# A change to a kernel

A Trainium2 kernel in Tile. Each change is traced through the code before it is run; then its result is given, and at the end why.

## The inputs

From the reference program:

~~~python
D_MODEL = 1024
BATCH = 1
SEQ = 1024
DEPTH = 1
HEAD_DIM = 64
N_HEADS = D_MODEL // HEAD_DIM
N_KV_HEADS = N_HEADS // 4
ATTN_WIDTH = N_HEADS * HEAD_DIM
KV_WIDTH = N_KV_HEADS * HEAD_DIM
WINDOW = 128
BLOCK = 128
ROT_DIM = HEAD_DIM // 4
ROPE_THETA = 500000.0
RNN_WIDTH = D_MODEL
RNN_BLOCK_WIDTH = 256
RNN_N_BLOCKS = RNN_WIDTH // RNN_BLOCK_WIDTH
LRU_C = 8.0
CONV_WIDTH = 4
NORM_EPS = 1e-6
SPLIT_SIZES = (ATTN_WIDTH, KV_WIDTH, KV_WIDTH, ATTN_WIDTH,
               RNN_WIDTH, RNN_WIDTH,
               D_MODEL, D_MODEL)
IN_WIDTH = sum(SPLIT_SIZES)
SPLIT_POINTS = tuple(int(v) for v in np.cumsum(SPLIT_SIZES)[:-1])
kernel_name = "hybrid_swa_sink_rglru_gated_block"
_drawn_inputs = setup_inputs
def setup_inputs(seed: int = 0) -> dict:
    key = jax.random.key(seed)
    ks = jax.random.split(key, 20)
    f32 = jnp.float32
    nrm = lambda k, shape, scale: jax.random.normal(k, shape, f32) * scale
    s = jax.nn.sigmoid(jnp.zeros(()))
    del s
    a_c = jax.random.uniform(ks[12], (DEPTH, RNN_WIDTH), f32, 0.9, 0.999)
    a_base = a_c ** (1.0 / LRU_C)
    lam = jnp.log(a_base) - jnp.log1p(-a_base)
    return {
        "x": nrm(ks[0], (BATCH, SEQ, D_MODEL), 1.0),
        "c": nrm(ks[1], (BATCH, D_MODEL), 1.0),
        "positions": jnp.broadcast_to(jnp.arange(SEQ, dtype=jnp.int32), (BATCH, SEQ)),
        "w_ada": nrm(ks[2], (DEPTH, D_MODEL, 3 * D_MODEL), 0.1 * D_MODEL ** -0.5),
        "b_ada": nrm(ks[3], (DEPTH, 3 * D_MODEL), 0.01),
        "norm_g": 1.0 + nrm(ks[4], (DEPTH, D_MODEL), 0.02),
        "w_in": nrm(ks[5], (DEPTH, D_MODEL, IN_WIDTH), D_MODEL ** -0.5),
        "attn_sinks": nrm(ks[6], (DEPTH, N_HEADS), 0.5),
        "conv_w": nrm(ks[7], (DEPTH, CONV_WIDTH, RNN_WIDTH), CONV_WIDTH ** -0.5),
        "conv_b": nrm(ks[8], (DEPTH, RNN_WIDTH), 0.01),
        "rg_wa": nrm(ks[9], (DEPTH, RNN_N_BLOCKS, RNN_BLOCK_WIDTH, RNN_BLOCK_WIDTH), RNN_BLOCK_WIDTH ** -0.5),
        "rg_ba": nrm(ks[10], (DEPTH, RNN_WIDTH), 0.01),
        "rg_wx": nrm(ks[11], (DEPTH, RNN_N_BLOCKS, RNN_BLOCK_WIDTH, RNN_BLOCK_WIDTH), RNN_BLOCK_WIDTH ** -0.5),
        "rg_bx": nrm(ks[13], (DEPTH, RNN_WIDTH), 0.01),
        "rg_lambda": lam,
        "w_attn_proj": nrm(ks[14], (DEPTH, ATTN_WIDTH, D_MODEL), ATTN_WIDTH ** -0.5),
        "w_rnn_proj": nrm(ks[15], (DEPTH, RNN_WIDTH, D_MODEL), RNN_WIDTH ** -0.5),
        "w_out": nrm(ks[16], (DEPTH, D_MODEL, D_MODEL), D_MODEL ** -0.5),
        "final_g": 1.0 + nrm(ks[17], (D_MODEL,), 0.02),
    }
def setup_inputs(seed=0):
    import zlib
    import numpy as np
    out = dict(_drawn_inputs(seed))
    spreads = {}
    factors = {'b_ada': 8.0,
     'norm_g': 8.0,
     'attn_sinks': 64.0,
     'conv_b': 200.0,
     'rg_wa': 64.0,
     'rg_ba': 64.0,
     'rg_wx': 5.856,
     'rg_bx': 200.0,
     'rg_lambda': 42.784,
     'w_attn_proj': 8.0,
     'final_g': 25.71}
    for name, (base, spread) in spreads.items():
        noise = np.random.default_rng([zlib.crc32(name.encode()), seed]).standard_normal(out[name].shape)
        drawn = base * np.exp(spread * noise) if base else spread * noise
        out[name] = __import__('jax').numpy.asarray(drawn.astype(out[name].dtype))
    for name, factor in factors.items():
        out[name] = (out[name] * factor).astype(out[name].dtype)
    return out
~~~

## The kernel

This version passes the check below. Parts that the changes do not touch are left out, as marked.

~~~python
import math
from contextlib import ExitStack, nullcontext
from itertools import chain
import numpy as np
import concourse.bass as bass
import concourse.tile as tile
from concourse import mybir
from concourse.masks import make_identity
from concourse._compat import with_exitstack
F32 = mybir.dt.float32
F32R = mybir.dt.float32r
U32 = mybir.dt.uint32
# ... lines 13 to 18 left out
P = 128
S = 1024
D = 1024
KC = 8
HALF = 512
# ... lines 24 to 28 left out
PK_BG, PK_BSH, PK_BSC, PK_NG, PK_CW, PK_CB, PK_BA, PK_BX, PK_LAM = (
# ... lines 30 to 39 left out
SL = [slice(0, HALF), slice(HALF, S)]
@with_exitstack
def tile_hybrid_block(ctx, tc, x, x_t, pk, rows, posr, posi, c_row, w_ss, w_gate, w_main, w_v,
                      w_g, w_ap, w_rp, w_out, out):
    nc = tc.nc
    V, A, G, T = nc.vector, nc.scalar, nc.gpsimd, nc.tensor
    def dma(dst, src, eng=nc.sync):
        dst, src = (a.bitcast(F32) if a.dtype == F32R else a for a in (dst, src))
        return eng.dma_start(dst, src)
# ... lines 49 to 52 left out
    def pool(st, name, bufs=1, **kw):
        return st.enter_context(tc.tile_pool(name=name, bufs=bufs, reuse_waits="tile", **kw))
    const = ctx.enter_context(tc.tile_pool(name="const", bufs=1))
# ... lines 56 to 58 left out
    wp = w_ctx.enter_context(tc.tile_pool(name="wp", bufs=1, side="right"))
    pb_ctx = ExitStack()
    pb = pb_ctx.enter_context(tc.tile_pool(name="pb", bufs=1, space=PSUM, side="right"))
    bk = [pb.tile([P, HALF], F32, name=f"bk{i}")[:] for i in range(4)]
# ... lines 63 to 65 left out
    ident = const.tile([P, P], F32, name="ident")
    rbig = const.tile([P, S], BF16, name="rbig")
    gate_bc = const.tile([P, 2, HALF], F32, name="gate_bc")
# ... lines 69 to 71 left out
    def load_half(src):
        t = wp.tile([P, HALF], F32, tag="r", name="r", bufs=6)
        dma(t[:] if len(src.shape) == 2 else t[:].rearrange("p (a t) -> p a t", a=2), src)
        return t[:]
    def slot():
        return (wp.tile([P, HALF], F32R, tag="wh", name="wh", bufs=5),
                wp.tile([P, HALF], F32R, tag="wl", name="wl", bufs=5))
    def cast(dst, src, scale=1.0):
        if scale == 1.0:
            A.copy(dst[0][:], src)
        else:
            A.activation(dst[0][:], src, AF.Copy, scale=scale)
    def rest(dst, src, scale=1.0):
        if scale == 1.0:
            V.tensor_tensor(out=dst[1][:], in0=src, in1=f32(dst[0][:]), op=ALU.subtract)
        else:
            V.scalar_tensor_tensor(out=dst[1][:], in0=src, scalar=scale, in1=f32(dst[0][:]),
                                   op0=ALU.mult, op1=ALU.subtract)
    def split(dst, src, scale=1.0):
        cast(dst, src, scale)
        rest(dst, src, scale)
        return dst
    def load_w(src, scale=1.0):
        t = [load_half(src[:, SL[i]]) for i in range(2)]
        return [split(slot(), t[i], scale) for i in range(2)]
# ... lines 97 to 111 left out
    wq_d = [tc.dram_tile([P, 7, HALF], F32, name=f"wq_d{c}") for c in range(4)]
# ... lines 113 to 119 left out
    for kc in range(KC):
        for lst, nm in ((hh, "hh"), (hl, "hl")):
            if kc < 4:
                a = hba.tile([P, HALF], F32R, name=f"{nm}a{kc}")
                b = b12.tile([P, HALF], F32R, name=f"{nm}b{kc}")
# ... lines 125 to 134 left out
    def mm_k(ps, w, kc, terms="hl", xh=hh, xl=hl, first=0, last=KC - 1):
# ... lines 136 to 141 left out
        for ww, xx in prods:
            for hf in range(2):
                mm = T.matmul(ps[hf], ww, xx[kc][hf],
# ... lines 145 to 152 left out
    order.enter_context(tc.manual_schedule(engines={ET.PE, ET.Activation, ET.DVE, ET.Pool,
                                                    ET.SP}))
    starts = []
    with ExitStack() as st:
        sp = pool(st, "start", side="right")
        first = [tuple(sp.tile([P, HALF], F32R, name=f"{n}0{i}") for n in ("wh", "wl"))
# ... lines 159 to 197 left out
        make_identity(nc, ident)
# ... lines 199 to 202 left out
        for hf in range(2):
            T.matmul(bk[2 + hf], one[0:1, :], c_row_t[:, SL[hf]], start=True, stop=True)
            A.copy(c_bc[:, SL[hf]], bk[2 + hf])
        def warm(n):
            for _ in range(n):
                T.transpose(bk[2][:, 0:P], one[:], ident[:])
        warm(40)
        def modulate(kc, a):
# ... lines 211 to 218 left out
            elif a:
                A.activation(gsc[:, kc:kc + 1], mods[:, 8 + kc:9 + kc], AF.Identity,
                             scale=pcol(PK_NG, kc), bias=pcol(PK_NG, kc))
        def tiny(name, n=64):
            return sp.tile([P, n], F32, name=name)
        def square(i):
            junk = sp.tile([P, D], BF16, tag="junk", name="junk")
            A.activation(junk[:], xt[i], AF.Square, accum_out=rr[:, i:i + 1])
# ... lines 227 to 231 left out
        def angles():
# ... lines 233 to 262 left out
            cons = [_split_const(u) for _, u in pieces]
            def weighted(name, which):
                t = tiny(name)
                for i, (piece, unit) in enumerate(pieces):
# ... lines 267 to 308 left out
        def table():
            A.activation(csn[:, 0:2, :].rearrange("p a t -> p (a t)"), trf, AF.Sin)
            G.tensor_scalar(out=csn[:, 2, :], in0=csn[:, 1, :], scalar1=-1.0, scalar2=None,
                            op0=ALU.mult)
            for a in range(3):
                dma(cs_d[a * 8:(a + 1) * 8, :].rearrange("f (b t) -> (f b) t", b=16),
                    csn[:, a, :], G)
            dma(cs4_d, cs_d.unsqueeze(1).to_broadcast([24, 4, S]), G)
        def root_of(hf):
            r1 = rr[:, 4 * hf:4 * hf + 4]
            A.activation(r1, r1, AF.Sqrt, scale=1.0 / D, bias=eps[:])
# ... lines 320 to 322 left out
        def scale(i, eng):
            o, r1 = xt[i][:, 0:2 * P], rr[:, i:i + 1]
            if eng is A:
                A.activation(o, o, AF.Copy, scale=r1)
# ... lines 327 to 329 left out
        def turn(kc, hf):
            for j in range(4):
                T.transpose(raw[kc][:, j * P:(j + 1) * P],
                            xt[4 * hf + j][:, kc * P:(kc + 1) * P], ident[:])
        def spread(hf, ps):
            for j in range(4):
                T.transpose(ps[:, j * P:(j + 1) * P],
                            rr[:, 4 * hf + j:4 * hf + j + 1].to_broadcast([P, P]), ident[:])
            A.copy(r_bc[:, SL[hf]], ps)
        def norm(kc):
            V.tensor_tensor(out=xT[kc][:], in0=xT[kc][:], in1=r_bc[:], op=ALU.mult)
        def high(kc, hf):
            A.activation(hh[kc][hf], xT[kc][:, SL[hf]] if kc else raw[0], AF.Identity,
                         scale=gsc[:, kc:kc + 1], bias=mods[:, kc:kc + 1])
        def affine(kc, hf=None):
            dst = xT[kc][:] if hf is None else xT[kc][:, SL[hf]]
            A.activation(dst, dst if hf is None else raw[0], AF.Identity,
                         scale=gsc[:, kc:kc + 1], bias=mods[:, kc:kc + 1])
        def low(kc, hfs=(0, 1)):
# ... lines 349 to 352 left out
        def cast_w(i, h):
            W0[i, h] = first[i] if h else slot()
# ... lines 355 to 361 left out
        def some(n):
            for _ in zip(range(n), steps):
                pass
        def terms_of(kc, hf, accs, terms):
            for i in accs:
                w, ps = starts[i]
                h_, l_ = w[kc // 4]
                cs = slice(kc % 4 * P, (kc % 4 + 1) * P)
                for ww, xs in ((h_, hh), (l_, hh), (h_, hl)):
                    if (xs is hl) == (terms == "l"):
                        T.matmul(ps[hf], ww[:, cs], xs[kc][hf],
                                 start=(kc == 0 and ww is h_ and xs is hh), stop=False)
        some(16)
        square(0)
# ... lines 376 to 379 left out
        square(2)
        some(99)
        square(3)
        root_of(0)
        invert(0)
        for i in range(4):
            scale(i, V)
# ... lines 387 to 401 left out
        A.copy(xT[1][:, SL[0]], raw[1])
        terms_of(0, 0, range(4), "h")
        def unread(n):
            for _ in range(n):
                T.matmul(raw[0], starts[0][0][0][0][:, 0:P], hh[0][0], start=True, stop=True)
        unread(6)
        square(4)
# ... lines 409 to 413 left out
        square(7)
        root_of(1)
        invert(1)
        for i in range(4, 8):
            scale(i, V if i < 6 else A)
# ... lines 419 to 424 left out
        A.copy(xT[1][:, SL[1]], raw[1])
# ... lines 426 to 438 left out
        for kc in range(1, KC):
# ... lines 440 to 443 left out
            else:
                affine(kc)
                for hf in range(2):
                    A.copy(hh[kc][hf], xT[kc][:, SL[hf]])
# ... lines 448 to 483 left out
            if kc in (5, 6, 7):
                for i in ((0,), (1,), (2, 3))[kc - 5]:
                    wv.append(slot())
# ... lines 487 to 500 left out
        V.tensor_tensor(out=b11, in0=b11, in1=b12_, op=ALU.subtract)
        V.tensor_tensor(out=b12_, in0=b12_, in1=b22, op=ALU.subtract)
        V.tensor_tensor(out=b22, in0=b22, in1=b11, op=ALU.add)
        V.tensor_tensor(out=b21, in0=b21, in1=b22, op=ALU.subtract)
    def operand(t):
        A.copy(nh[t][:], xT[t][:])
    def operand_low(t):
        nl[t] = hx.tile([P, S], F32R, tag="X", name="nl")
        V.tensor_tensor(out=nl[t][:], in0=xT[t][:], in1=f32(nh[t][:]), op=ALU.subtract)
# ... lines 510 to 517 left out
    G.memset(ctab[64:128, :], 1.0)
    W["mle"] = const.tile([P, 64], U32, name="mle")
    mf = rpp.tile([P, HALF], F32, tag="rh", name="mf", bufs=2)[:, :P]
    G.memset(mf[:, 0:64], 1.0)
    for e in range(2):
        o = mf[64 * e:64 * e + 64, 0:64]
        G.affine_select(out=o, in_=o, pattern=[[-1, 64]], compare_op=ALU.is_ge, fill=0.0, base=0,
                        channel_multiplier=1)
    G.tensor_copy(W["mle"][:], mf[:, 0:64])
    zero = rpp.tile([P, HALF], F32, tag="rl", name="zero", bufs=2)
    G.memset(zero[:, :2 * P], 0.0)
    for b in range(2):
        dma(ctab[b * 32:(b + 1) * 32, :], cs4_d[0:8].rearrange("f j t -> (f j) t"), G)
    dma(stab[0:32, :], cs4_d[16:24].rearrange("f j t -> (f j) t"), G)
    dma(stab[32:64, :], cs4_d[8:16].rearrange("f j t -> (f j) t"), G)
    for g in range(NG):
        dma(vs_d[g][:, 0:2, :], zero[0:64, :2 * P].rearrange("p (i c) -> p i c", i=2), G)
    def blk(w=HALF):
        return stp.tile([P, HALF], F32, tag="c", name="c", bufs=5)[:, :w]
    def rope_a(src, th, dst):
        t = {}
        def f1():
            t["sw"], t["ra"] = blk(), blk()
            V.tensor_tensor(out=t["ra"], in0=src(), in1=ctab[:, SL[th]], op=ALU.mult)
            A.copy(t["sw"][0:32, :], src()[32:64, :])
            A.copy(t["sw"][32:64, :], src()[0:32, :])
# ... lines 544 to 547 left out
        return [("AD", 1.16, 0.69, f1), ("D", 0, 1.38, f2)] + rope_b(
            lambda: t["ra"], th, dst, 0)
    def rope_b(src, th, dst, r0=P):
        t = {}
        def f1():
            t["h"] = rpp.tile([P, HALF], F32R, tag="rh", name="rhi", bufs=2)
            A.copy(t["h"][:], src())
        def f2():
            t["l"] = rpp.tile([P, HALF], F32R, tag="rl", name="rlo", bufs=2)
            V.tensor_tensor(out=t["l"][:], in0=src(), in1=f32(t["h"][:]), op=ALU.subtract)
            for n_, r in ("h", r0), ("l", r0 + 2 * P):
                if len(dst.shape) == 2:
                    dma(dst[r:r + P, SL[th]], t[n_][:])
                else:
                    dma(dst[8 * th:8 * th + 8, r:r + P, :].rearrange("x p q -> p x q"),
                        t[n_][:].rearrange("p (x q) -> p x q", q=64), G)
# ... lines 564 to 575 left out
    waiting = [], [], []
    def background(d):
        for n, todo in enumerate(waiting * 3):
# ... lines 579 to 588 left out
    def slots(d):
        t = []
        def f():
            t.append(W["slot"])
            return W["slot"] >= t[0] + d
        return f
    def at_slot(t, *steps):
        for i, st_ in enumerate(steps):
            for one in st_ if isinstance(st_, list) else [st_]:
                fixed.setdefault(t + i, []).append(one)
    def ahead(t, *steps):
        for i, st_ in enumerate(steps):
            fixed.setdefault(t + i, [])[:0] = st_ if isinstance(st_, list) else [st_]
    SLOT, GATE = 2.75, 5.5
    ROOMY = (59, 63), (117, 124)
    def product(ps, w, b, first=True):
        h, l = w
        for kc in range(4):
            c = slice(kc * P, (kc + 1) * P)
            for i, (ww, xx_) in enumerate(((h, 0), (l, 0), (h, 1))):
                W["pe"] = T.matmul(ps, ww[:, c], b[kc][xx_],
                                   start=(first and kc == 0 and i == 0),
                                   stop=(kc == 3 and i == 2), skip_group_check=not first)
    class Pair:
        def __init__(self, c, sinks, scale=1.0):
            self.c, self.sinks, self.scale = c, sinks, scale
        def place(self, s, par, last, put_):
            b1, b2, b3 = bk[0], bk[1 + par], bk[3]
            R, O, sc = {}, {}, self.scale
            self.ops, self.banks = O, (b1, b2, b3, bk[2 - par])
# ... lines 619 to 622 left out
            def tsum(dst, a, b, op):
                def f():
                    R[dst] = wp.tile([P, HALF], F32, tag="ws", name="ws", bufs=3)[:]
                    V.tensor_tensor(out=R[dst], in0=R[a], in1=R[b], op=op)
                return "D", 0, 0.69, f
            def hi(n):
                def f1():
                    O[n] = slot()
# ... lines 631 to 634 left out
            SUB, ADD = ALU.subtract, ALU.add
            at_slot(s - 6, [load("A11"), load("A21")], load("A22"), load("A12"))
            put_(s - 2, [hi("A11"), tsum("S1", "A21", "A22", ADD)],
# ... lines 638 to 644 left out
            def keep(n, src):
                def f():
                    T_[n] = stp.tile([P, HALF], F32, tag=n, name=n)
                    A.copy(T_[n][:], src)
                return "A", 0.58, 0, f
            at_slot(s + 1, ("A", 0.58, 0, lambda: A.copy(b1, b2)))
            at_slot(s + 2, keep("p5", b3))
            at_slot(s + 4, keep("u2", b2))
            at_slot(s + 5, *self.sinks["C11"](lambda: b1))
# ... lines 654 to 664 left out
            if last:
                def add():
                    V.tensor_tensor(out=T_["u2"][:], in0=T_["u2"][:], in1=self.banks[3], op=ADD)
                (_, _, _, last_tanh), = self.sinks["C21"](lambda: T_["u2"][:])
# ... lines 669 to 678 left out
    def store(dst, src):
        if "att" in W:
            behind.append(lambda: dma(dst, src))
        else:
            dma(dst, src)
# ... lines 684 to 686 left out
    def tanh_sinks(dst, silu):
        def steps(j, th):
            def sink(s):
                t = {}
                def f1():
                    t["t"] = blk()
                    A.activation(t["t"], s(), AF.Tanh, scale=0.5)
                    if not silu:
                        tail.append(lambda: dma(dst[j][:, SL[th]], t["t"], G))
                        if "att" not in W:
                            tail.pop()()
                def f2():
                    V.scalar_tensor_tensor(out=t["t"], in0=t["t"], scalar=1.0, in1=s(),
                                           op0=ALU.add, op1=ALU.mult)
                    store(dst[j][:, SL[th]], t["t"])
# ... lines 702 to 708 left out
    def place(pairs):
        for i, p in enumerate(pairs):
            p.place(7 * i, (i + len(pairs) + 1) % 2, i == len(pairs) - 1,
                    ahead if i and pairs[i - 1] in Q else next_ if i else at_slot)
    def run(pairs, extra):
        n = len(pairs)
        for t in range(-6, 7 * n + 14):
# ... lines 716 to 728 left out
            W["slot"] = t
# ... lines 730 to 745 left out
    def xr_sinks(hb):
# ... lines 747 to 753 left out
        def copy(ic):
            return lambda s: [("A", 0.58, 0, lambda: A.copy(row(ic)[:, SL[0]], s()))]
        def half(ic):
            return lambda: row(ic)[:, SL[1]]
        def conv(ic):
            def add(s):
                c, t = 2 * hb + ic, {}
                x_ = xr[ic]
                def base():
                    t["xc"] = W["rn"].tile([P, S], F32, tag="xc", name="xc", bufs=2)
                    A.activation(t["xc"][:], x_[:], AF.Identity,
                                 scale=pcol(PK_CW + 24, c), bias=pcol(PK_CB, c))
# ... lines 766 to 770 left out
                def hi():
                    t["h"] = W["rn"].tile([P, S], F32R, tag="xa", name="xch", bufs=2)
                    A.copy(t["h"][:], t["xc"][:])
# ... lines 774 to 792 left out
        first = copy(0)
        other = copy(1)
# ... lines 795 to 798 left out
    def gate_weights(hb, oc):
# ... lines 800 to 802 left out
        def f1():
            t["w"] = slot()
# ... lines 805 to 818 left out
    def start_gates(hb):
# ... lines 820 to 823 left out
        if hb < 3:
            one, two = [], [asks[-1]]
            for todo, steps_ in ((one, c0), (two, c1)):
                for i, step in enumerate(steps_):
# ... lines 828 to 840 left out
    def extra():
        if not gq or Load.pe < max(W.get((n_, *gq[0]), d_) for n_, d_ in (
                ("ready", 1e9), ("free", 0.0))):
            return 0.0
        hb, oc = gq.pop(0)
        wh, wl = W["gw", hb, oc]
        res = []
        for which in range(2):
            ps = psm.tile([P, 1024], F32, tag="main", name="pgate")
            for ic in range(2):
                h_, l_ = W["xc", hb, ic][:2]
                c0 = which * 256 + ic * P
                for i, (ww, xx_) in enumerate(((wh, h_), (wl, h_), (wh, l_))):
                    for hf in range(2):
                        W["pe"] = T.matmul(ps[:, SL[hf]], ww[:, c0:c0 + P], xx_[:, SL[hf]],
                                           start=(ic == 0 and i == 0),
                                           stop=(ic == 1 and i == 2))
            res.append(ps)
        W["g", (hb, oc)] = res
        if (hb, oc) == (3, 1):
            for c in (KC - 2, KC - 1):
                W["gg", c] = W["rn"].tile([P, S], F32, tag="xcl", name="gg", bufs=2)
                dma(W["gg", c][:], sgr_d[c])
        return GATE
    def after_gates(hb, oc):
        c, t = 2 * hb + oc, {}
        def tl(n, tag=None, dt=F32):
            late = c == KC - 1 and n in ("rz", "it")
            t[n] = (W["rn"] if late else gate_pool()).tile(
                [P, S], dt, tag="xa" if late else tag or n, name=n, bufs=2 if late else 1)
            return t[n][:]
        def a1():
            A.activation(tl("rz"), W["g", (hb, oc)][0][:], AF.Sigmoid, bias=pcol(PK_BA, c))
        def a2():
            A.activation(tl("it"), W["g", (hb, oc)][1][:], AF.Sigmoid, bias=pcol(PK_BX, c))
        def d1():
            V.scalar_tensor_tensor(out=t["rz"][:], in0=t["rz"][:], scalar=pcol(PK_BSH, c),
                                   in1=rbig[:], op0=ALU.mult, op1=ALU.max)
        def d2():
            V.tensor_tensor(out=t["it"][:], in0=t["it"][:], in1=W["xc", hb, oc][2][:],
                            op=ALU.mult)
            W["used", c] = Load.dve
        def a3():
            A.activation(tl("th"), t["rz"][:], AF.Tanh)
        def a4():
            A.activation(tl("av"), t["rz"][:], AF.Exp, scale=-1.0)
        def a5():
            A.activation(t["rz"][:], t["av"][:], AF.Square)
        def d3():
            V.scalar_tensor_tensor(out=t["th"][:], in0=t["rz"][:], scalar=1.0, in1=t["th"][:],
                                   op0=ALU.add, op1=ALU.mult)
        def a6():
            A.activation(t["th"][:], t["th"][:], AF.Sqrt, scale=2.0 ** 20)
            A.activation(pcol(PK_BG, 0), pcol(PK_BG, 0), AF.Sigmoid)
        def d4():
            V.scalar_tensor_tensor(out=t["it"][:], in0=t["th"][:], scalar=2.0 ** -10,
                                   in1=t["it"][:], op0=ALU.mult, op1=ALU.mult)
            if hb < 3:
                dma(tl("gg", "th"), sgr_d[c])
            else:
                t["gg"] = W["gg", c]
        def d5():
            V.tensor_tensor_scan(out=t["rz"][:], data0=t["av"][:], data1=t["it"][:],
                                 initial=0.0, op0=ALU.mult, op1=ALU.add)
        def d6():
            if hb < 3:
                V.tensor_tensor(out=t["rz"][:], in0=t["rz"][:], in1=t["gg"][:], op=ALU.mult)
                return
            for i in range(2):
                V.tensor_tensor(out=wq[2 * oc + i][:].rearrange("p a t -> p (a t)"),
                                in0=t["rz"][:, SL[i]], in1=t["gg"][:, SL[i]], op=ALU.mult)
        def a7():
            A.copy(tl("yh", "av", F32R), t["rz"][:])
            dma(yh_d[c], t["yh"][:])
        def d7():
            V.tensor_tensor(out=tl("yl", "it", F32R), in0=t["rz"][:], in1=f32(t["yh"][:]),
                            op=ALU.subtract)
            dma(yl_d[c], t["yl"][:])
# ... lines 919 to 925 stand in the diff
        gm = pool(gm_ctx, "gm", side="right")
        t = {}
        def load(c):
            t[c] = gm.tile([P, D], F32, tag="stage", name="wg", bufs=2)
            dma(t[c][:], w_gate[c * P:(c + 1) * P, :])
        def row():
            for i in range(2):
                t[KC, i] = wq[i][:].rearrange("p a t -> p (a t)").bitcast(I32)
                dma(t[KC, i], posi[:, SL[i]].to_broadcast([P, HALF]))
        def start():
            t["c"] = gm.tile([P, D], F32, name="cb")
            dma(t["c"][:], c_row.to_broadcast([P, D]))
            load(0)
            load(1)
        def step(c):
            if c == KC:
                for i in range(2):
                    V.tensor_scalar(out=rbig[:, SL[i]], in0=t[c, i], scalar1=0.0, scalar2=200.0,
                                    op0=ALU.is_equal, op1=ALU.mult)
            else:
                V.scalar_tensor_tensor(out=t[c][:], in0=t[c][:], scalar=0.25, in1=t["c"][:],
                                       op0=ALU.mult, op1=ALU.mult,
                                       accum_out=gate_bc[:, 0, c:c + 1])
        def out_row():
            col = gate_bc[:, 0, 0:KC]
            V.scalar_tensor_tensor(out=col, in0=pk_t[:, PK_BG:PK_BG + KC], scalar=0.25, in1=col,
                                   op0=ALU.mult, op1=ALU.add)
            dma(gate_d.rearrange("o (p c) -> p (o c)", c=KC), col)
            W["gate"] = True
        def spare(base):
            return pk_t[:, base:base + 8]
        lam = pk_t[:, PK_LAM:PK_LAM + 8]
        def lam_a():
            u = spare(PK_BSC)
            A.activation(u, lam, AF.Abs)
            A.activation(u, u, AF.Exp, scale=-1.0)
        def lam_0():
            u, w = spare(PK_BSC), spare(PK_NG)
            V.tensor_scalar(out=w, in0=u, scalar1=2.0, scalar2=None, op0=ALU.add)
            V.reciprocal(w, w)
            V.tensor_tensor(out=w, in0=w, in1=u, op=ALU.mult)
            V.tensor_tensor(out=u, in0=w, in1=w, op=ALU.mult)
            V.memset(spare(PK_BSH), 1.0 / 19.0)
        def lam_j(j):
            p_ = spare(PK_BSH)
            V.tensor_tensor(out=p_, in0=p_, in1=spare(PK_BSC), op=ALU.mult)
            V.tensor_scalar(out=p_, in0=p_, scalar1=1.0 / (2 * j + 1), scalar2=None, op0=ALU.add)
        def lam_1():
            p_, w = spare(PK_BSH), spare(PK_NG)
            V.tensor_tensor(out=p_, in0=p_, in1=w, op=ALU.mult)
            V.tensor_scalar(out=w, in0=lam, scalar1=-8.0, scalar2=0.0, op0=ALU.mult, op1=ALU.max)
            V.scalar_tensor_tensor(out=p_, in0=p_, scalar=16.0, in1=w, op0=ALU.mult,
                                   op1=ALU.add)
        waiting[2].extend([slots(4), [("S", 0, 0, start)], slots(3)])
        todo = [[("A", 1.5, 0, lam_a)], [("D", 0, 1.0, lam_0)]]
        todo += [[("D", 0, 1.05, lambda j=j: [lam_j(j - i) for i in range(3)])]
                 for j in (8, 5, 2)]
        todo += [[("D", 0, 0.6, lam_1)]]
        for c in range(KC + 1):
            waiting[2].append([("D", 0, 1.28, lambda c=c: step(c))])
            if c + 2 <= KC:
                waiting[2].extend([slots(1), [("S", 0, 0, lambda c=c: load(c + 2) if c + 2 < KC
                                               else None)]])
            if c == 1:
                waiting[2].append([("S", 0, 0, row)])
            waiting[2].extend(todo[c:c + 1] or [slots(1)])
        waiting[2].extend([[("D", 0, 0.1, out_row)], slots(6),
                           [("S", 0, 0, lambda: dma(
                               gate_bc[:].rearrange("p a t -> p (a t)"),
                               gate_d.to_broadcast([P, D])))]])
        for kc in range(4):
            for q in range(2):
                if (kc, q) == (1, 1):
                    waiting[2].append(lambda: False)
                waiting[2].extend(out_weights(kc, slice(q * 256, q * 256 + 256)))
    def idle():
        t = W["slot"]
        return (t < 80 and (not waiting[0] or waiting[0][0] in asks)) or (
            any(a <= t < b for a, b in ROOMY) and Load.dve <= Load.pe + 3.6)
    def out_weights(kc, cols):
# ... lines 1006 to 1008 left out
        TT, SUB = V.tensor_tensor, ALU.subtract
        def load():
            for t, k in ((t1, kc), (t2, kc + 4)):
                dma(t[:], w_out[k * P:(k + 1) * P, :].rearrange(
                    "p (a t) -> p a t", a=2)[:, :, cols], nc.sync if "att" in W else G)
        def gated():
            for t in (t1, t2):
                TT(out=t[:], in0=t[:], in1=gate_bc[:, :, cols], op=ALU.mult)
            dma(wq_d[kc][:, 0, cols], b11, G)
            dma(wq_d[kc][:, 3:5, cols], t2[:], G)
        def one():
            TT(out=nt1, in0=b11, in1=b12, op=SUB)
            TT(out=nt3, in0=b12, in1=b22, op=SUB)
            dma(wq_d[kc][:, 1:3, cols], t3[:], G)
        def two():
            TT(out=t2_, in0=b22, in1=nt1, op=ALU.add)
            TT(out=nt4, in0=b21, in1=t2_, op=SUB)
            dma(wq_d[kc][:, 5:7, cols], t4[:], G)
        return [[("S", 0, 0, load)], slots(2), idle, [("D", 0, 1.38, gated)], idle,
                [("D", 0, 0.84, one)], idle, [("D", 0, 0.84, two)], slots(1)]
    def v_prep(g):
# ... lines 1030 to 1039 left out
        def f2():
            for n_ in ("vs", "dv"):
                t[n_] = vpp.tile([P, 8, P], F32R, tag=n_, name=n_)
            A.copy(t["vs"][:, :, 0:64], t["v"][:])
            A.copy(t["dv"][:, :, 0:64], t["d"][:])
        def f3():
            for n_, d_, dst in (("v", "vs", vs_d), ("d", "dv", dv_d)):
                V.tensor_tensor(out=t[d_][:, :, 64:128], in0=t[n_][:],
                                in1=f32(t[d_][:, :, 0:64]), op=ALU.subtract)
                for b in range(2):
                    dma(dst[g][:, 2 + b:18:2, :], t[d_][64 * b:64 * b + 64], G)
# ... lines 1051 to 1054 left out
    at = psx = None
    U, twice = {}, {}
    def open_attn():
# ... lines 1058 to 1060 left out
        at = pool(at_ctx, "at", side="right")
# ... lines 1062 to 1067 left out
        for e in range(2):
            r = slice(64 * e, 64 * e + 64)
            G.tensor_copy(W["sink"][r, :], all_[r].rearrange("p (x e) -> p x e", e=2)[:, :, e])
        fill_sink()
    def load_k(m):
# ... lines 1073 to 1078 left out
        if m > 1:
            twice.setdefault(2 * m - 2, []).append(
                lambda: G.tensor_copy(ks[64:128, :, lo:], ks[0:64, :, lo:]))
# ... lines 1082 to 1093 left out
    def load_v(m):
# ... lines 1095 to 1097 left out
        a, b = slice(0, 64), slice(64, 128)
        e = G if m < 2 else nc.sync
        dma(vb[a], vs_d[g][:, i0:i0 + 4, :], e)
        dma(vd[a], dv_d[g][:, i0 + 2:i0 + 6, :], e)
        if m < 2:
            dma(vb[b], vs_d[g][:, i0 + 1:i0 + 5, :], G)
            dma(vd[b], dv_d[g][:, i0 + 2:i0 + 6, :], G)
        else:
            dma(vb[b, 3, :], vs_d[g][:, i0 + 4, :], e)
            twice.setdefault(2 * m + 1, []).extend([
                lambda: G.tensor_copy(vb[b, 0:3, :], vb[a, 1:4, :]),
                lambda: G.tensor_copy(vd[b], vd[a])])
        U["v", m] = vb, vd
    def sink(u):
# ... lines 1112 to 1114 left out
        def fill():
            if u % 8 == 0:
                G.memset(px[:, :, 0:64], -1e30)
                G.memset(px[:, 0:2, 64:P], -1e30)
            G.tensor_copy(px[:].rearrange("p (h a) k -> p h a k", h=2)[:, :, :, P],
                          gs.unsqueeze(1).to_broadcast([P, 2, 2]))
        return fill
    def scores(u):
# ... lines 1123 to 1126 left out
        for j in range(4):
# ... lines 1128 to 1131 left out
            for b in range(2):
                W["pe"] = T.matmul(s_ps[:, j, first:192], w, ks[:, b, t0 + first:t0 + 192],
# ... lines 1134 to 1138 left out
    def maxima_a(u):
        s_ps, px, sm = U["s", u]
        if u % 8:
            A.copy(px[:, :, 0:P], s_ps[:, :, 0:P])
        else:
            A.copy(px[:, 2:4, 64:P], s_ps[:, 2:4, 64:P])
# ... lines 1145 to 1148 left out
        V.tensor_reduce(out=sm[:, 0, :], in_=px[:], axis=AX.X, op=ALU.max, negate=True)
# ... lines 1150 to 1158 left out
        V.tensor_tensor(out=p, in0=p, in1=den.unsqueeze(2).to_broadcast([P, 4, P]),
                        op=ALU.mult)
    def transposed(u):
        px = U.pop(("s", u))[1]
        pt = psx.tile([P, 4, P], F32, tag="t", name="pt")
        for j in range(4):
            W["pe"] = T.transpose(pt[:, j, :], px[:, j, 0:P], ident[:])
        U["t", u] = [pt]
    def split_a(u):
        phc = at.tile([P, 4, P], F32R, tag="phc", name="phc")
        A.copy(phc[:], U["t", u][0][:])
# ... lines 1170 to 1173 left out
        V.tensor_tensor(out=plc[:], in0=pt[:], in1=f32(phc[:]), op=ALU.subtract)
        U["m", u] = phc, plc
    def masks(u):
        pieces = U["m", u]
        cm = at.tile([P, 4, P], F32R, tag="cm", name="cm")
        for i, s_ in enumerate(pieces):
            G.affine_select(out=cm[64 * i:64 * i + 64].rearrange("p g (e q) -> p (g e) q", e=2),
# ... lines 1181 to 1184 left out
    def values(u):
# ... lines 1186 to 1190 left out
        for i, (b, m, h) in enumerate(prods):
            js = slice(2 * h, 2 * h + 2)
            W["pe"] = T.matmul(pv[:, js, :], b[:, u % 2 * 2 + h, :], m[:, js, :],
                               start=(i == 0), stop=(i >= len(prods) - 2),
                               skip_group_check=True)
        U["pv", u] = [pv[:].rearrange("p (h a) (e q) -> p a e h q", h=2, e=2)]
    def join_a(u):
# ... lines 1198 to 1200 left out
        A.copy(obv[0:64], pvv[64:128, :, 0])
        A.copy(obv[64:128], pvv[0:64, :, 1])
# ... lines 1203 to 1212 left out
        V.tensor_tensor(out=yo[0:64], in0=pvv[0:64, :, 0], in1=obv[0:64], op=ALU.add)
        V.tensor_tensor(out=yo[64:128], in0=pvv[64:128, :, 1], in1=obv[64:128], op=ALU.add)
# ... lines 1215 to 1221 left out
    def prep_r(e, i):
        def f1():
            O[e, i] = slot()
# ... lines 1225 to 1233 left out
    def y_direct(c):
        j = 2 * (c - 6)
        yh[c], yl[c] = [[t[j + i][0] for i in range(2)] for t in (hh, hl)]
        for i in range(2):
            src = wq[j + i][:].rearrange("p a t -> p (a t)")
            later_a.append(lambda i=i, src=src: A.copy(yh[c][i], src))
# ... lines 1240 to 1252 left out
    def rp_steps():
# ... lines 1254 to 1261 left out
        def finish(c):
            def f():
                flush()
                t = W["tout"].tile([P, S], F32, tag="rp", name="rp32")
                A.copy(t[:], rp_acc[c % 2][:])
# ... lines 1267 to 1273 left out
        for i, (c, k) in enumerate(seq):
# ... lines 1275 to 1295 left out
    def a_alloc():
        for g in range(NG):
            for lst, nm in ((AH, "ah"), (AL, "al")):
                if lst is AL and g == 3:
                    t = [W["hpool"].tile([P, HALF], F32R, name="al6", bufs=1)]
                    t += [wp.tile([P, HALF], F32R, tag="ws", name="al7", bufs=3)
# ... lines 1302 to 1311 left out
    def a_prep(m):
# ... lines 1313 to 1317 left out
        def f2():
            if not AH:
                a_alloc()
            A.copy(U["ah", g][:, :, t0:t0 + 256], y[:])
        def f3():
# ... lines 1323 to 1326 left out
            else:
                for a in range(2):
                    o = AL[g][a][t0 // HALF][:, t0 % HALF:t0 % HALF + 256]
# ... lines 1330 to 1341 left out
    def v_product(ps, th):
        for kc, i in [(kc, i) for j in range(2) for kc in range(KC) for i in (j, j + 2)]:
            o = ps[i // 2][:, (i % 2) * 256:(i % 2) * 256 + 256]
            ts_ = slice(i * P, (i + 1) * P)
            wh, wl = wv[kc // 2]
            cols = slice((kc % 2) * 256, (kc % 2) * 256 + 256)
            T.matmul(o, hh[kc][th][:, ts_], wh[:, cols], start=(kc == 0), stop=False)
            T.matmul(o, hh[kc][th][:, ts_], wl[:, cols], start=False, stop=False)
            T.matmul(o, hl[kc][th][:, ts_], wh[:, cols], start=False, stop=(kc == KC - 1))
    def v_store(ps, th):
        for i in range(2):
            vv = rpp.tile([P, HALF], F32, tag="rl" if th else "rh", name="vv", bufs=2)
            A.copy(vv[:], ps[i])
# ... lines 1355 to 1363 left out
    for hf in range(2):
        A.copy(kept[hf], starts[3][1][hf])
# ... lines 1366 to 1384 left out
    T.matmul(bk[0], hh[0][0][:, 0:P], hh[0][0], start=True, stop=True)
# ... lines 1386 to 1406 left out
    for _ in range(7 * (len(pairs) - N_ATT) - 4):
# ... lines 1408 to 1413 left out
    while W["slot"] < 7 * (len(pairs) - N_ATT) + 1:
# ... lines 1415 to 1418 left out
    def outs(n):
        for _ in range(min(n, len(rest_out))):
# ... lines 1421 to 1428 left out
    def fill():
        for _ in steps:
            yield
            if W["slot"] == s_last + 7:
                break
        for _ in steps:
# ... lines 1435 to 1439 left out
    left = 7 * len(pairs) - W["slot"] + 32
# ... lines 1441 to 1445 left out
    for u in range(32 + 3):
# ... lines 1447 to 1462 left out
        for _ in range(todo):
# ... lines 1464 to 1513 left out
    for _ in more:
# ... lines 1515 to 1529 left out
    mt, sr, ss, ps = ([None] * KC for _ in range(4))
    TT = V.tensor_tensor
    ADD, SUB, MUL = ALU.add, ALU.subtract, ALU.mult
    def ap_k(c, kcs):
        for kc in kcs:
# ... lines 1535 to 1545 left out
    def merge1(c):
        V.scalar_tensor_tensor(out=mt[c][:], in0=sr[c][:], scalar=1.0, in1=mt[c][:], op0=ADD,
                               op1=MUL)
    def merge2(c):
        V.scalar_tensor_tensor(out=ss[c][:], in0=ss[c][:], scalar=1.0, in1=ps[c][:], op0=ADD,
                               op1=MUL)
        TT(out=mt[c][:], in0=mt[c][:], in1=ss[c][:], op=ADD)
    def naturals(c):
        ths = range(1 if c < 4 else 2)
        for th in ths:
            A.copy(hh[c][th], mt[c][:, SL[th]])
# ... lines 1557 to 1559 left out
    def sums(kc):
        s2, ns3, ns4, s1 = [mt[kc + o][:, t] for o in (0, 4) for t in SL]
        TT(out=s1, in0=s1, in1=ns3, op=ADD)
# ... lines 1563 to 1566 left out
    def prep_sum(n, j):
# ... lines 1568 to 1570 left out
        for q in range(2):
            A.copy(t[:, 0, SL[q]], src[q])
# ... lines 1573 to 1579 left out
    def prep_right(n, src=None):
        kc = n % 4
        if src is None:
            src = wr[RT[n // 4]][:, kc, :]
        right_op[n] = split(slot(), src)
    first_w = []
    def load_b11():
        for kc in range(4):
            first_w.append(load_half(wq_d[kc][:, 0, :]))
    def load_wr(n):
        wr[n] = hpool.tile([P, 4, HALF], F32, tag="H", name="wr")
        for kc in range(4):
            dma(wr[n][:, kc, :], wq_d[kc][:, PART[n], :])
    x1, x2 = [], {}
# ... lines 1594 to 1620 left out
        if c + 1 < KC:
            for i in range(2):
                prep_r(KC + c + 1, i)
        if c < 6:
            outs(4)
        if c == 7:
            for n in (1, 2):
                prep_right(n, first_w[n])
        merge1(c)
        if c + 1 < KC:
            merge_loads(c + 1)
        merge2(c - 1)
        if c + 1 < KC:
            merge_load2(c + 1)
        naturals(c - 1)
        if c in (5, 6):
            sums(c - 5)
        if c > 5:
            n = 0 if c == 6 else 3
            prep_right(n, first_w[n])
        if c == 5:
            load_b11()
    load_wr("B21")
    load_wr("NT1")
    load_wr("B22")
    merge2(7)
    psy_ctx.close()
    psr_ctx.close()
    pso = pool(ctx, "pso", space=PSUM)
    bo = [pso.tile([P, HALF], F32, name=f"bo{i}")[:] for i in range(8)]
    b1, b2 = bo[:4], bo[4:]
    bank = [b2, b1, b1, b1, b2, b2, b2]
    fresh = {0, 2}
    def left_of(p, kc):
        n = PH[p]
        if n[0] == "A":
            c, th = kc + 4 * (n[2] == "2"), n[1] == "2"
            return hh[c][th], hl[c][th]
        return left_op[n, kc]
    def products(p, kc, i, dst=None, sl=slice(0, HALF), new=None):
        h, l = left_of(p, kc)
        wh_, wl_ = right_op[4 * p + kc]
        ts_ = slice(i * P, (i + 1) * P)
        new = p in fresh if new is None else new
        for j, (a, b) in enumerate(((h, wh_), (h, wl_), (l, wh_))):
            T.matmul(bank[p][i] if dst is None else dst, a[:, ts_], b[:][:, sl],
                     start=(new and kc == 0 and j == 0), stop=(kc == 3 and j == 2),
                     skip_group_check=not new)
    def add_x(dst, src, op):
        TT(out=dst, in0=dst, in1=src, op=op)
    jk = wp.tile([P, HALF], F32, tag="r", name="jk", bufs=6)
    def load_x2(i):
        rows_ = slice((4 + i) * P, (5 + i) * P)
        if i < 2:
            t = tpool.tile([P, D], F32, tag="gate" if i else "sr", name="xo", bufs=1)
            dma(t[:], x[rows_, :])
            x2[i] = t[:, SL[0]], t[:, SL[1]]
        else:
            x2[i] = [load_half(x[rows_, t]) for t in SL]
    def square(ap, acc, w=HALF):
        A.activation(jk[:, :w], ap, AF.Square, accum_out=acc)
    def small():
        return wp.tile([P, HALF], F32, tag="ws", name="fst", bufs=3)
    def guard(f, e, n=1):
        V.tensor_scalar(out=f[:, 0:n], in0=e, scalar1=1.0 / D, scalar2=EPS, op0=MUL, op1=ADD)
    def root(f):
        A.activation(f[:, 2:3], f[:, 1:2], AF.Sqrt, scale=1.0 / D, bias=f[:, 0:1])
        V.reciprocal(f[:, 3:4], f[:, 2:3])
    def roots1():
        e, l = pk_t[:, 0:4], pk_t[:, 4:8]
        TT(out=e, in0=e, in1=l, op=ADD)
        guard(pk_t, e, 4)
        A.activation(e, e, AF.Sqrt)
        V.reciprocal(e, e)
    def row1(i):
        a, b = [x1[i][:, t] for t in SL]
        A.activation(a, a, AF.Copy, scale=pcol(0, i))
# ... lines 1698 to 1711 stand in the diff
        p, kc = n // 4, n % 4
        for i in range(4):
            products(p, kc, i)
        if n == 0:
            naturals(7)
            for i in range(4):
                load_x1(i, "ss" if i > 1 else "xo", 2)
            fg_bc = W["tout"].tile([P, S], F32, tag="rp", name="fg_bc")
            dma(fg_bc[:], rows[0:1, 0:D].to_broadcast([P, D]))
        if n == 3:
            for i in range(4):
                A.copy(b1[i], b2[i])
        if n + 4 < 28:
            prep_right(n + 4)
        if n in (2, 4):
            sums(2 if n == 2 else 3)
        if n == 4:
            for i in (2, 3, 0):
                load_x2(i)
        if n == 5:
            load_x2(1)
        at = {5: ("S1", 0), 8: ("S1", 1), 9: ("NS4", 0), 10: ("NS4", 1), 12: ("S2", 0),
              14: ("S2", 1), 16: ("NS3", 0), 18: ("NS3", 1)}
        if n in at:
            prep_sum(*at[n])
        if n in (10, 12, 16):
            load_wr({10: "T2", 12: "NT3", 16: "NT4"}[n])
        if n == 7:
            for i in range(4):
                add_x(x1[i][:, SL[0]], b1[i], ADD)
            for i in range(4):
                square(x1[i][:, SL[0]], pcol(0, i))
        if n == 11:
            for i in range(4):
                add_x(x2[i][1], b1[i], SUB)
        if n == 15:
            for i in range(4):
                add_x(x1[i][:, SL[1]], b1[i], SUB)
        if n == 19:
            for i in range(4):
                add_x(x1[i][:, SL[1]], b2[i], ADD)
            for i in range(4):
                square(x1[i][:, SL[1]], pcol(4, i))
        if n in (13, 14):
            for i in (2 * n - 26, 2 * n - 25):
                TT(out=x1[i][:, SL[0]], in0=x1[i][:, SL[0]], in1=fg_bc[:, SL[0]], op=MUL)
        if n == 21:
            roots1()
        if n in (21, 22):
            for i in (2 * n - 42, 2 * n - 41):
                row1(i)
    for i in range(4):
        add_x(x2[i][1], b2[i], ADD)
    add_x(x2[3][0], b2[3], ADD)
    for i in range(4):
        square(x2[i][1], pcol(8, i))
# ... lines 1768 to 1779 stand in the diff
        for kc in range(4):
            products(6, kc, i)
        add_x(x2[i][0], b2[i], ADD)
        square(x2[i][0], f[:, 1:2])
        if i < 2:
            root(f)
            list(scale2(i, f))
    f = small()
    last_cut(0, f)
    root(fs[2])
    TT(out=f[:, 5:6], in0=f[:, 4:5], in1=pcol(8, 3), op=ADD)
    guard(f, f[:, 5:6])
    third = scale2(2, fs[2])
    next(third)
# ... lines 1794 to 1800 stand in the diff
    cols = []
    r1 = list(range(0, 32))
    r2 = list(range(32, 64))
    def quad(base):
        for rr in (r1, r2):
            cols.extend(base + 64 * j + d for d in rr for j in range(4))
    quad(1024)
    for g in range(4):
        quad(256 * g)
    cols.extend(range(1536, 1536 + 5 * 1024))
    return np.array(cols)
def _chunks(w):
    k, n = w.shape
    return np.ascontiguousarray(
        w.reshape(k // 128, 128, n // 128, 128).transpose(2, 1, 0, 3).reshape(n // 128, 128, k))
def _pc(v):
    return np.asarray(v).reshape(-1, 128).T
def arrange(inputs):
    i = {k: np.asarray(v) for k, v in inputs.items()}
    w_in = i["w_in"][0]
    w_ada = i["w_ada"][0]
    b_ada = i["b_ada"][0]
    cw = i["conv_w"][0]
    a = {}
    a["x"] = np.ascontiguousarray(i["x"][0])
    a["x_t"] = np.ascontiguousarray(i["x"][0].T)
    a["pk"] = np.ascontiguousarray(np.concatenate(
        [b_ada[2048:].reshape(P, KC), _pc(b_ada[:1024]), _pc(b_ada[1024:2048]), _pc(i["norm_g"][0])]
        + [_pc(cw[k]) for k in range(4)]
        + [_pc(i["conv_b"][0]), _pc(i["rg_ba"][0]), _pc(i["rg_bx"][0]), _pc(i["rg_lambda"][0])],
        axis=1))
    a["rows"] = np.concatenate([i["final_g"], i["attn_sinks"][0]])[None, :]
    pos = i["positions"][0]
    f = (np.float32(THETA) ** (-np.arange(0, ROT, 2, dtype=np.float32) / np.float32(ROT)))
    posr = np.broadcast_to(pos.reshape(1, 16, 64), (8, 16, 64)).reshape(128, 64)
    a["posr"] = np.concatenate([np.ascontiguousarray(posr).view(np.float32),
                                np.repeat(f.astype(np.float32), 16)[:, None]], axis=1)
    a["posi"] = np.ascontiguousarray(pos[None, :])
    a["c_row"] = np.ascontiguousarray(i["c"])
    a["w_ss"] = np.ascontiguousarray(
        np.concatenate([w_ada[:, :2048], b_ada[None, :2048]]).T)
    a["w_gate"] = np.ascontiguousarray(
        w_ada[:, 2048:].T.reshape(P, KC, D).transpose(1, 0, 2).reshape(D, D))
    a["w_main"] = _chunks(w_in[:, _main_cols()])
    a["w_v"] = np.ascontiguousarray(
        w_in[:, 1280:1536].reshape(2, 4, 128, 256).transpose(0, 2, 1, 3).reshape(2, 128, 1024))
    wg = np.stack([i["rg_wa"][0], i["rg_wx"][0]], axis=1)
    a["w_g"] = np.ascontiguousarray(
        wg.reshape(4, 2, 2, 128, 2, 128).transpose(0, 4, 3, 1, 2, 5).reshape(8, 128, 512))
    a["w_ap"] = _chunks(i["w_attn_proj"][0])
    a["w_rp"] = _chunks(i["w_rnn_proj"][0])
    a["w_out"] = np.ascontiguousarray(i["w_out"][0])
    return a
def kernel(**inputs):
    import concourse.bacc as bacc
    from concourse.bass_utils import run_bass_kernel_spmd
    arrays = arrange(inputs)
    nc = bacc.Bacc("TRN2", target_bir_lowering=False, num_devices=1,
                   dynamic_dma_scratch_size=4096)
    args = [nc.dram_tensor(n, a.shape, mybir.dt.from_np(a.dtype), kind="ExternalInput").ap()
            for n, a in arrays.items()]
    o = nc.dram_tensor("out", (S, D), F32, kind="ExternalOutput").ap()
    with tile.TileContext(nc, schedule_with_timeline_sim=True) as tc:
        tile_hybrid_block(tc, *args, o)
    r = run_bass_kernel_spmd(nc, [arrays], core_ids=[0])
    return np.asarray(r.results[0]["out"]).reshape(1, S, D)
~~~

## The check

Each version is built for the chip and then run in the instruction-level simulator with its race detector on. The run must end, and the outputs must be finite and agree with the reference within bounds. A version can fail by a data race, a semaphore race, a deadlock, NaN or inf, wrong values, a read of memory that it has not written, or a refusal by the build. The simulator fills memory that was never written with NaN and refuses most reads of bytes that still belong to an earlier tile. Tile gives a tile its slot at its first write; tiles of one tag take their slots in the order in which the code first writes them, while other ready work may be reordered; a deadlock over slots is found when the kernel is built. The race detector takes semaphore waits and drains, with what follows from them, as order. Queue order serves between TensorE's matmuls and transposes, except in the row-tile case below; on another engine it does not order a compute instruction's write after an earlier compute instruction's read, whatever the distance. It also counts as data races, when nothing orders them, two engines on one PSUM bank and 32-partition quadrant, reads included; two matmuls from different row tiles of one tiling mode into one bank and quadrant; and two Pool instructions in which different Q7 cores both read or both write the same 16 partitions, the cores being counted from each operand's start partition. A wait on an engine's compute instruction covers its earlier compute instructions. Most reads of SBUF or PSUM bytes last written under another tensor's name are refused, padding included.

## Change 1, to the kernel above

~~~diff
--- before.py
+++ after.py
@@ -919,7 +919,7 @@
         return [[[("A", 2.4, 0, a1)]], [[("A", 1.11, 0, a2), ("D", 0, 1.28, d1)]],
                 [[("A", 2.35, 0, a3)], [("D", 0, 1.22, d2)]],
                 [[("A", 1.06, 0, a4), ("A", 1.06, 0, a5)]], [[("D", 0, 1.22, d3)]],
-                [[("A", 2.35, 0, a6)]], [[("D", 0, 1.22, d4)], [("D", 0, 2.29, d5)]],
+                [[("A", 3.6, 0, a6)]], [[("D", 0, 1.22, d4)], [("D", 0, 2.29, d5)]],
                 [[("D", 0, 1.22, d6)]]] + ([[], []] if hb == 3 else [
                     [[("A", 1.05, 0, a7)]], [[("D", 0, 1.22, d7)]]])
     def gate_row():
@@ -1698,14 +1698,14 @@
         V.scalar_tensor_tensor(out=b, in0=b, scalar=pcol(0, i), in1=fg_bc[:, SL[1]], op0=MUL,
                                op1=MUL)
         dma(out[i * P:(i + 1) * P, :], x1[i][:])
-    def scale2(i, f, eng=nc.sync):
+    def scale2(i, f):
         a, b = x2[i]
         A.activation(b, b, AF.Copy, scale=f[:, 3:4])
         yield
         V.scalar_tensor_tensor(out=a, in0=a, scalar=f[:, 3:4], in1=fg_bc[:, SL[0]], op0=MUL,
                                op1=MUL)
         t = (4 + i) * P
-        dma(out[t:t + P, SL[1]], b, eng)
+        dma(out[t:t + P, SL[1]], b)
         dma(out[t:t + P, SL[0]], a)
         yield
     for n in range(24):
@@ -1768,12 +1768,31 @@
         gate_fg = x2[i][1]
         G.tensor_tensor(out=gate_fg, in0=gate_fg, in1=fg_bc[:, SL[1]], op=MUL)
     fs = [small() for _ in range(3)]
+    QR = [slice(256 * h, 256 * h + 256) for h in range(2)]
+    rest_x, (one_r, _) = slot(), slot()
+    A.copy(one_r[:, 0:P], ident[:])
+    split([t[:, 0:256] for t in rest_x], x2[3][0][:, QR[1]])
     def last_cut(h, f):
-        sl = slice(256 * h, 256 * h + 256)
+        dst = b1[2 + h][:, 0:256]
+        if h:
+            for i in range(2):
+                T.matmul(dst, one_r[:, 0:P], rest_x[i][:, 0:256], start=(i == 0), stop=False)
         for kc in range(4):
-            products(6, kc, 3, b1[2 + h][:, 0:256], sl, True)
-        add_x(x2[3][0][:, sl], b1[2 + h][:, 0:256], ADD)
-        square(x2[3][0][:, sl], f[:, 1:2] if h else f[:, 4:5], 256)
+            products(6, kc, 3, dst, QR[h], not h)
+        if h:
+            square(dst, f[:, 1:2], 256)
+        else:
+            add_x(x2[3][0][:, QR[0]], dst, ADD)
+            square(x2[3][0][:, QR[0]], f[:, 4:5], 256)
+    def scale_last(f):
+        a, b = x2[3]
+        rows_ = slice(7 * P, 8 * P)
+        for h, engines in enumerate(((nc.sync, G), (A, nc.sync))):
+            A.activation(b[:, QR[h]], b[:, QR[h]], AF.Copy, scale=f[:, 3:4])
+            V.scalar_tensor_tensor(out=a[:, QR[h]], in0=b1[3][:, 0:256] if h else a[:, QR[0]],
+                                   scalar=f[:, 3:4], in1=fg_bc[:, QR[h]], op0=MUL, op1=MUL)
+            for t, o, eng in ((b, HALF, engines[0]), (a, 0, engines[1])):
+                dma(out[rows_, o + 256 * h:o + 256 * h + 256], t[:, QR[h]], eng)
     for i in range(3):
         f = fs[i]
         guard(f, pcol(8, i))
@@ -1794,7 +1813,7 @@
     last_cut(1, f)
     next(third)
     root(f)
-    list(scale2(3, f, A))
+    scale_last(f)
     w_ctx.close()
     order.close()
 def _main_cols():
~~~

### Trace

1. The diff, hunk by hunk.
 - `after_gates`: the cost attached to `a6` goes from 2.35 to 3.6. It is a number for the work placer; no tile changes.
 - `scale2`: the `eng` argument goes; the store of `b` always goes out on `nc.sync`. It is now used for i = 0, 1, 2 only.
 - New tail setup: `QR` (two 256-column ranges), `rest_x, (one_r, _) = slot(), slot()`, a copy of `ident` into `one_r`, a split of `x2[3][0][:, QR[1]]` into `rest_x`. Tags `wh` and `wl` of `wp`.
 - `last_cut`: for h = 1, two extra matmuls into `b1[3][:, 0:256]`, then products with `new` False; the square reads PSUM directly.
 - `scale_last`: replaces `scale2(3, f, A)`; column quarters of `x2[3]`, with stores on SP, Pool and Activation queues.

2. The `a6` cost. The tuple is `("A", 3.6, 0, a6)`, whose function is unchanged. It feeds accounting in `run`, whose lines 716 to 745 are partly left out. It can move where background steps land, but Tile still derives the dependencies from the calls. The printed lines show no fault here.

3. `scale2` without `eng`. The remaining callers are `list(scale2(i, f))` for i < 2 and `third = scale2(2, fs[2])`; neither passes an engine. `third` yields twice: `next(third)` is called twice, so both stores are issued. Closed.

4. PSUM accumulation in `last_cut`. For h = 0, `dst = b1[2][:, 0:256]`, no extra matmul, `new = True`, so kc = 0, j = 0 starts the group. For h = 1, `dst = b1[3][:, 0:256]`; the i = 0 matmul has `start=True`, i = 1 does not, and the twelve products run with `new = False`, so `start` stays False, `skip_group_check` is True, and kc = 3, j = 2 stops. Under the Trainium skill's PSUM page, the first matmul of the group clears the written bits of the bank and the rest add. One group per bank. The sum is x-high + x-low + product, which is what `add_x` would have formed. Values are sound.

5. Operands. `one_r[:, 0:P]` is [128,128] F32R, `rest_x[i][:, 0:256]` is [128,256] F32R; the output is 256 fp32, within one bank. `split` receives a list of APs; `dst[0][:]` and `f32(dst[0][:])` both work on the 256-wide slices. `square(dst, ...)` has ScalarE reading PSUM and writing `jk` in SBUF. The V read of `b1[3]` in `scale_last` has a single PSUM tensor input. Legal.

6. Slots of the new tiles. `slot()` is `wp.tile([P, HALF], F32R, tag="wh", name="wh", bufs=5)` and the same for `wl`. `right_op[n] = split(slot(), src)` uses the same two tags. Which `right_op` entries are live at the tail? In the loop `for n in range(24)`, `if n + 4 < 28: prep_right(n + 4)` runs; first trip n = 0 makes 4, a middle trip n = 12 makes 16, the last trip n = 23 makes 27. After the loop, `products(6, kc, ...)` reads `right_op[4 * p + kc]`, so entries 24, 25, 26 and 27. Each holds one `wh` and one `wl` slot.

7. When are 24 to 27 released? `products(6, kc, i)` reads them for i = 0, 1, 2, then `last_cut(0, f)` and finally `last_cut(1, f)`, where `b[:][:, sl]` with sl = `QR[1]` reads `wh_` for j = 0 and 2 and `wl_` for j = 1. So the last reader of each is in `last_cut(1)`. All four stay held until then.

8. Count for `wl`: 24 to 27 hold four, `rest_x[1]` is the fifth. The discarded `_` is never written; a tile gets its slot at its first write, so it takes none. 5 of 5: fits.

9. Count for `wh`: 24 to 27 hold four. First new write is `A.copy(one_r[:, 0:P], ident[:])`, the fifth slot, free once entry 23 or earlier is released: `products(5, 3, i)` at n = 23 are its last reads, and they precede. Next is `cast` in `split([t[:, 0:256] for t in rest_x], ...)`, an `A.copy` into `rest_x[0]`, the sixth. With `bufs=5`, it must wait for one of 24, 25, 26, 27 or `one_r` to be released.

10. Can any of those go before `rest_x[0]` is needed? `one_r` is read by `T.matmul(dst, one_r[:, 0:P], rest_x[i][:, 0:256], ...)` for h = 1, which itself reads `rest_x[0]`. So `one_r` is released only after `rest_x[0]` has been written. Entries 24 to 27 are released after the products of `last_cut(1)`; those are written in the code after the `rest_x` matmuls, accumulate into the same `dst`, and sit behind them on TensorE, which `order.enter_context(tc.manual_schedule(engines={ET.PE, ...` keeps in code order. MATMULs start and complete in program order, per the Trainium skill's TensorE page.

11. The cycle is therefore: write of `rest_x[0]` waits for a `wh` slot; the slot waits for the `last_cut(1)` products or the `one_r` matmul; those wait for the matmul that reads `rest_x[0]`; it waits for the write. Also, the Activation queue holds this copy ahead of the later `square(x2[i][0], ...)` calls. Would a different allocation order help? If `rest_x[0]` got the fifth slot, `one_r` would be the sixth, and the same matmul needs it too. No order escapes with five slots.

12. Could the tag be larger, or an entry freed earlier? The printed `slot` fixes `bufs=5`; `prep_right` is printed whole and uses `slot()`. The old tail had four live pairs at this point, so the fifth was spare; the change needs two more `wh`. Omitted users of `slot()` could only hold more.

13. Remaining places, briefly. `scale_last`: for h = 0, `b[:, QR[0]]` is scaled after the Pool multiply `gate_fg`, a tracked dependency; `a[:, QR[0]]` was summed in `last_cut(0)`. For h = 1, `a[:, QR[1]]` is written by V from `b1[3]`; its earlier readers in `split` are tracked by Tile. The four stores cover columns 512..767, 0..255, 768..1023, 256..511 of rows 896..1023: all distinct, complete. `root(f)` reads `f[:, 0:1]` from `guard` and `f[:, 1:2]` from the square of h = 1. Sound.

14. Weighing. The arithmetic, banks and stores all close. The `wh` tag needs six simultaneous slots out of five, with a circular release, on every schedule. The forecast is a slot deadlock, found while the kernel is built, before anything is simulated.

Verdict before the run: it deadlocks (chance of passing: 4 in 100).

### Result

The version deadlocked.

~~~text
DeadlockException: Deadlock detected!
Tile wh_8917 (needed by I-8922, InstTensorCopy from kernel.py::81) is waiting for a slot of tag 'wh' (without tag= or offset=, a tile's tag is its name) of pool 'wp' (bufs=5); all of that tag's slots are held by wh_8833, wh_8849, wh_8875, wh_8897, wh_8919.
If the tiles on a line above must be live at the same time, raise bufs= for their tag or give some of them another tag.
  line 1882, in kernel: with tile.TileContext(nc, schedule_with_timeline_sim=True) as tc:
~~~

## Trying a fix

Steps 9 to 11 found it. `wh_8917` is `rest_x[0]`, wanted by the copy I-8922 in `cast`; the five holders are entries 24 to 27 and `one_r`, `wh_8919`. The repair needs one `wh` fewer: `one_r` fits columns 256 to 383 of `rest_x[0]`, which the split leaves unused.

~~~diff
--- before.py
+++ after.py
@@ -1770,5 +1770,6 @@
     fs = [small() for _ in range(3)]
     QR = [slice(256 * h, 256 * h + 256) for h in range(2)]
-    rest_x, (one_r, _) = slot(), slot()
+    rest_x = slot()
+    one_r = rest_x[0][:, 256:256 + P]
     A.copy(one_r[:, 0:P], ident[:])
     split([t[:, 0:256] for t in rest_x], x2[3][0][:, QR[1]])
~~~

Entries 24 to 27 plus `rest_x` make five `wh` and five `wl`, and the fifth of each is free once the products of n = 23 have read entry 23. The identity and the high part occupy disjoint columns of 512, and both are written before TensorE reads them. The remaining risk is a fault that the build refusal hid, such as in the quarter stores or the reads of `b1[3]`; the trace closes those, so a pass is likely. Chance of passing: 89 in 100.

The patched version stopped with an error in the simulator.

~~~text
RuntimeError: Attempt to read from psum tensor bo3_8374 but that data is in the middle of an accumulation group. 
~~~

### A second try, on top of the first

The slot fault is gone; the build ends, and a second fault that it hid shows. The message refuses a read of `bo3`, that is `b1[3]`, inside an open group; it does not name the reader, in code order first `square(dst, f[:, 1:2], 256)`. In `last_cut(1, f)` the change starts a group with `start=(i == 0), stop=False`, group check on. The twelve products get `new` False, hence `skip_group_check=True`; only the last has `stop`. Likely a skipping matmul's `stop` does not close a checked group. Phases 2 and 3 show the form that passes: phase 2 closes its own group, then phase 3 adds to `b1` with the check skipped. The repair must close the group on the second `rest_x` matmul. No other printed place opens with the check and closes without it.

~~~diff
--- before.py
+++ after.py
@@ -1778,5 +1778,5 @@
         if h:
             for i in range(2):
-                T.matmul(dst, one_r[:, 0:P], rest_x[i][:, 0:256], start=(i == 0), stop=False)
+                T.matmul(dst, one_r[:, 0:P], rest_x[i][:, 0:256], start=(i == 0), stop=(i == 1))
         for kc in range(4):
             products(6, kc, 3, dst, QR[h], not h)
~~~

The checked group of two matmuls now closes itself, and the products add to it with `start` False, as phase 3 does after phase 2. `stop` does not clear the written bits, so the sum keeps its first terms. No tile, slot or read moves. The remaining risk is a third fault behind this one, in the tail that the simulator had not reached, or a different cause for the open group. Chance of passing: 88 in 100.

The patched version passed the check.

The run confirms both edits together, not on a chip. It bears out that a checked group must be closed by a checked matmul; the second try had called that likely. Sharing one tile cures the slot fault and keeps the x term in PSUM. `stop=(i == 1)` alters no sum: it cures the second fault for the check only. The second try's "must close the group on the second `rest_x` matmul" was too strict: by the same rule, running the twelve products under the check, with `start` still False, would let the last of them close the group, though that was not run. The two edits keep every hunk of the change, but its `a6` cost hunk was not tested alone.

## Why change 1 failed

The deciding rule comes from the check: tiles that live at the same time need one slot each, and a deadlock over slots is found at the build. The old tail was protected because `last_cut` made no tile and added x with `add_x`.

The second fault has its own rule: the simulator refuses a read of PSUM in an open group, and, as the runs bear out, a `stop` on a matmul with `skip_group_check=True` does not close a group opened with the check. The old `last_cut` passed `True` for `new` in both halves, so each group opened and closed under the check. The Trainium skill's PSUM page gives the last-matmul flag no observable effect in hardware, so only the simulator's record of the group was open; the sum in `b1[3]` was complete once the last product had ended.

On a chip. The build stops while the instructions are being ordered, so no program exists and nothing reaches a chip.

The trace in hindsight. The forecast was right, by the true cause; steps 9 to 11 decided it. The `wl` count of step 8 agrees with the run of the first try, which got past the build. Step 2 rested on left-out lines of `run`, as it said. Step 4 missed the second fault: it took the `stop` at kc = 3, j = 2 to end the group, although the check is skipped there, and so step 14 was wrong that the banks close. Step 5 called the reads of `b1[3]` by `square` and in `scale_last` legal, although both came while the simulator still held that group open; the first try relied on this when it wrote that the trace closes those reads. The arithmetic of step 4 and the stores of step 13 are kept in the patched version, which passes.

To carry over. When a change adds tiles of a tag already in use, count per tag every tile still live at the new first writes. If they exceed the slots, check whether some holder can be released without the waiting tile: its last readers must neither need that tile nor be kept in queue order behind an instruction that does.
